# A change to a kernel

A Trainium2 kernel in Tile. Each change is traced through the code before it is run; then its result is given, and at the end why.

## The inputs

From the reference program:

~~~python
D_MODEL = 1024
BATCH = 1
SEQ = 128
DEPTH = 4
DEC_BATCH = 1
DEC_SEQ = 256
PAST_LEN = 128
GRID_W = 64
N_MIXERS = 3
N_LRU_LAYERS = (DEPTH + 2) // 3
N_SC_LAYERS = (DEPTH + 1) // 3
N_POOL_LAYERS = DEPTH // 3
D_RNN = D_MODEL
N_LRU_BLOCKS = 16
LRU_BLOCK = D_RNN // N_LRU_BLOCKS
LRU_CONV_W = 4
LRU_PAD_L = 2
LRU_PAD_R = 1
LRU_C = 8.0
SC_CONV_W = 3
POOL_WINDOWS = (2, 4, 8, 16)
N_POOL_GROUPS = 4
POOL_GROUP = D_MODEL // N_POOL_GROUPS
D_FF = 4 * D_MODEL
ALPHA = (2.0 * DEPTH) ** 0.25
BETA = (8.0 * DEPTH) ** -0.25
LN_EPS = 1e-5
kernel_name = 'hybrid_rglru_shortconv_pool_diffusion_step'
_drawn_inputs = setup_inputs
def setup_inputs(seed: int = 0) -> dict:
    key = jax.random.key(seed)
    ks = jax.random.split(key, 32)
    f32 = jnp.float32
    def nrm(k, shape, s):
        return jax.random.normal(k, shape, f32) * s
    u = jax.random.uniform(ks[20], (N_LRU_LAYERS, 2, D_RNN), f32, minval=0.9, maxval=0.999)
    sig = u ** (1.0 / LRU_C)
    lam = jnp.log(sig) - jnp.log1p(-sig)
    return {
        'x_prompt': nrm(ks[0], (BATCH, SEQ, D_MODEL), 1.0),
        'x_sample': nrm(ks[1], (DEC_BATCH, DEC_SEQ, D_MODEL), 1.0),
        'state_lru': nrm(ks[2], (DEC_BATCH, N_LRU_LAYERS, 2, D_RNN), 0.5),
        'c': nrm(ks[3], (DEC_BATCH, D_MODEL), 1.0),
        'c_ctx': nrm(ks[4], (D_MODEL,), 1.0),
        'w_mod': nrm(ks[5], (DEPTH, D_MODEL, 6 * D_MODEL), D_MODEL ** -0.5),
        'b_mod': nrm(ks[6], (DEPTH, 6 * D_MODEL), 0.02),
        'ln_g': 1.0 + nrm(ks[7], (DEPTH, 2, D_MODEL), 0.02),
        'ln_b': nrm(ks[8], (DEPTH, 2, D_MODEL), 0.02),
        'mlp_w1': nrm(ks[9], (DEPTH, D_MODEL, D_FF), D_MODEL ** -0.5),
        'mlp_b1': nrm(ks[10], (DEPTH, D_FF), 0.02),
        'mlp_w2': nrm(ks[11], (DEPTH, D_FF, D_MODEL), BETA * D_FF ** -0.5),
        'mlp_b2': nrm(ks[12], (DEPTH, D_MODEL), 0.02),
        'lru_w_in': nrm(ks[13], (N_LRU_LAYERS, D_MODEL, 2 * D_RNN), D_MODEL ** -0.5),
        'lru_conv_w': nrm(ks[14], (N_LRU_LAYERS, LRU_CONV_W, D_RNN), LRU_CONV_W ** -0.5),
        'lru_conv_b': nrm(ks[15], (N_LRU_LAYERS, D_RNN), 0.02),
        'lru_w_a': nrm(ks[16], (N_LRU_LAYERS, 2, N_LRU_BLOCKS, LRU_BLOCK, LRU_BLOCK), LRU_BLOCK ** -0.5),
        'lru_b_a': nrm(ks[17], (N_LRU_LAYERS, 2, D_RNN), 0.02),
        'lru_w_x': nrm(ks[18], (N_LRU_LAYERS, 2, N_LRU_BLOCKS, LRU_BLOCK, LRU_BLOCK), LRU_BLOCK ** -0.5),
        'lru_b_x': nrm(ks[19], (N_LRU_LAYERS, 2, D_RNN), 0.02),
        'lru_lambda': lam,
        'lru_w_out': nrm(ks[21], (N_LRU_LAYERS, D_RNN, D_MODEL), BETA * D_RNN ** -0.5),
        'sc_w_in': nrm(ks[22], (N_SC_LAYERS, D_MODEL, 3 * D_MODEL), D_MODEL ** -0.5),
        'sc_conv_w': nrm(ks[23], (N_SC_LAYERS, SC_CONV_W, D_MODEL), SC_CONV_W ** -0.5),
        'sc_w_out': nrm(ks[24], (N_SC_LAYERS, D_MODEL, D_MODEL), BETA * D_MODEL ** -0.5),
        'pool_w': nrm(ks[25], (N_POOL_LAYERS, N_POOL_GROUPS, POOL_GROUP, POOL_GROUP), BETA * POOL_GROUP ** -0.5),
        'pool_scale': 1.0 + nrm(ks[26], (N_POOL_LAYERS, D_MODEL), 0.1),
    }
def setup_inputs(seed=0):
    import zlib
    import numpy as np
    out = dict(_drawn_inputs(seed))
    spreads = {}
    factors = {'mlp_b1': 4.834, 'mlp_b2': 3.475, 'lru_b_a': 8.0, 'lru_b_x': 8.0, 'pool_scale': 3.84}
    for name, (base, spread) in spreads.items():
        noise = np.random.default_rng([zlib.crc32(name.encode()), seed]).standard_normal(out[name].shape)
        drawn = base * np.exp(spread * noise) if base else spread * noise
        out[name] = __import__('jax').numpy.asarray(drawn.astype(out[name].dtype))
    for name, factor in factors.items():
        out[name] = (out[name] * factor).astype(out[name].dtype)
    return out
~~~

## The kernel

This version passes the check below. Parts that the changes do not touch are left out, as marked.

~~~python
import heapq
import math
from contextlib import ExitStack
import numpy as np
import concourse.bass as bass
import concourse.tile as tile
from concourse import mybir
from concourse._compat import with_exitstack
F32 = mybir.dt.float32
F32R = mybir.dt.float32r
I32 = mybir.dt.int32
AF = mybir.ActivationFunctionType
ALU = mybir.AluOpType
P = 128
D = 1024
C = D // P
DEPTH = 4
TP = 128
TS = 256
T = TP + TS
DFF = 4 * D
ALPHA = (2.0 * DEPTH) ** 0.25
LN_EPS = 1e-5
GRID_W = 64
WINDOWS = (2, 4, 8, 16)
CONDS = ((0, TP), (TP, T))
LG = 388
LB = 392
LRU_SEG = ((0, TP, 0), (TP + 3, TP + 3 + TS, TP))
SCB = T + 3
PG = T + 8
PBUF = T + 24
BLK = 16
def ktouter(ms, kts):
    return [(k, m) for k in kts for m in ms]
def mouter(ms, kts):
    return [(k, m) for m in ms for k in kts]
# ... lines 38 to 41 left out
ORD_LIN = ktouter([8, 9, 0, 1], K8) + mouter([10, 11, 2, 3, 12, 13, 4, 5, 14, 15, 6, 7], K8)
ORD_LOUT = (
# ... lines 44 to 51 left out
SC_M = [m for c in range(8) for m in (8 + c, 16 + c, c)]
ORD_SCIN = ktouter(SC_M[:4], K8) + mouter(SC_M[4:], K8)
ORD_OUT = mouter(range(8), K8)
ORD_POOL = [(2 * g + k, 2 * g + m) for g in range(4) for m in range(2) for k in range(2)]
PCOLS = {}
_n = 0
for _name, _w in (
# ... lines 59 to 70 left out
    ("lam", 2 * C * 2),
    ("edge", 2 * C * 2 * 3),
    ("h0b", 2 * C),
    ("scw", C * 3),
    ("psc", C * 2),
):
    PCOLS[_name] = (_n, _n + _w)
    _n += _w
NPAR = _n
NEARLY = PCOLS["pos"][1]
RAW_BUFS = 4
W_BUFS = 4
@with_exitstack
def backbone_kernel(ctx, tc, xT, inv, par, wmod0, wmod, w1, w2, lin, lgate, lout, scin, scout, poolw, y_out, st_out):
    nc = tc.nc
    act, vec, gp, pe = nc.scalar, nc.vector, nc.gpsimd, nc.tensor
    const = ctx.enter_context(tc.tile_pool(name="const", bufs=1))
    rawp = ctx.enter_context(tc.tile_pool(name="rawp", bufs=RAW_BUFS))
    wp = ctx.enter_context(tc.tile_pool(name="wp", bufs=W_BUFS))
    hidp = ctx.enter_context(tc.tile_pool(name="hidp", bufs=16))
    hp = ctx.enter_context(tc.tile_pool(name="hp", bufs=8))
    tmpp = ctx.enter_context(tc.tile_pool(name="tmpp", bufs=9))
    psp = ctx.enter_context(tc.tile_pool(name="psp", bufs=7, space=bass.MemoryType.PSUM))
    psg = ctx.enter_context(tc.tile_pool(name="psg", bufs=1, space=bass.MemoryType.PSUM))
    uid = [0]
    def nm(s):
        uid[0] += 1
        return f"{s}_{uid[0]}"
    def acc():
        return psp.tile([P, 512], F32, tag="acc", name=nm("acc"))
    def tmp(n=T):
        return tmpp.tile([P, LB], F32, tag="tmp", name=nm("tmp"))[:, :n]
    def cst(n, name, dt=F32):
        return const.tile([P, n], dt, tag=name, name=name)
    items = []
    def X(fn):
        items.append(("x", fn))
    def G(ap, fn):
        items.append(("g", ap, fn))
    def W(ap, tiles):
        raw = ["raw", ap, (len(tiles) + 7) // 8]
        for i in range(0, len(tiles), 8):
            items.append(("w", raw, i // 8, tiles[i : i + 8]))
    def SPLIT(*ks):
        items.append(("s", ks))
    tickno = [0]
    heap = []
    seq = [0]
    def defer(n, fn):
        seq[0] += 1
        heapq.heappush(heap, (tickno[0] + n, seq[0], fn))
    def tick():
        tickno[0] += 1
        while heap and heap[0][0] <= tickno[0]:
            heapq.heappop(heap)[2]()
    def flush():
        while heap:
            heapq.heappop(heap)[2]()
    def mm3(ps, hi, lo, xs, first, last, lazy=None):
        xhi, xlo = xs
        pe.matmul(ps, lhsT=hi, rhs=xhi, start=first, stop=False)
        pe.matmul(ps, lhsT=lo, rhs=xhi, start=False, stop=False)
        late = lambda: pe.matmul(ps, lhsT=hi, rhs=xlo, start=False, stop=last)
        if lazy is None:
            late()
        else:
            lazy.append(late)
    def linear(blocks, order, rhs, n, done, kt, wide=0):
        open_ = {}
        lazy, fin = [], []
        def make(i, k, m):
            def f(hi, lo):
                if m not in open_:
                    open_[m] = [acc(), 0]
                ps, cnt = open_[m]
                mm3(ps[:, :n], hi, lo, rhs(k), cnt == 0, cnt == kt - 1, lazy if i < wide else None)
                open_[m][1] += 1
                if cnt == kt - 1:
                    del open_[m]
                    fin.append((m, ps))
                if i >= wide or i % 4 == 3:
                    for g in lazy:
                        g()
                    lazy.clear()
                    for a in fin:
                        done(*a)
                    fin.clear()
            return f
        for i in range(0, len(order), BLK):
            W(blocks[i // BLK], [make(i + t, k, m) for t, (k, m) in enumerate(order[i : i + BLK])])
    def split_hi_lo(src, hi, lo, on_lo=None):
        act.activation(hi, src, AF.Copy)
        (on_lo or vec).tensor_tensor(lo, src, hi.bitcast(F32), op=ALU.subtract)
    par_e = cst(NEARLY, "par_e")
    par_t = cst(NPAR, "par")
    def pv(name):
        a, b = PCOLS[name]
        return par_t[:, a:b]
    ones_s = cst(P, "ones_s")
    ones_m = cst(P, "ones_m")
    sil = const.tile([P, C, 32], F32, tag="sil", name="sil")
    sth = cst(C * 2, "sth")
    ag = cst(DEPTH * 2 * C * 2, "ag")
    ab = cst(DEPTH * 2 * C * 2, "ab")
# ... lines 175 to 181 left out
    ssb = cst(T, "ssb")
    lruA, lruB = cst(2 * LB, "lruA"), cst(2 * LB, "lruB")
    Xt = [cst(T, f"X{c}") for c in range(C)]
    modT = {}
    comb = {}
    def lnv(t, l, j):
        o = (l * 2 + j) * C * 2
        return t[:, o : o + C * 2]
    def col(t, c, k):
        i = 2 * c + k
        return t[:, i : i + 1]
    def lru_col(t, j, c, d):
        i = (j * C + c) * 2 + d
        return t[:, i : i + 1]
# ... lines 196 to 200 left out
        vec.tensor_scalar(sth, sth, 1.0, 0.5, op0=ALU.add, op1=ALU.mult)
# ... lines 202 to 220 left out
        vec.tensor_tensor(y, y, lam, op=ALU.max)
        vec.tensor_scalar(y, y, 85.0, -1.0, op0=ALU.min, op1=ALU.mult)
        vec.tensor_scalar(n, y, 1.4426950408889634, mag, op0=ALU.mult, op1=ALU.add)
# ... lines 224 to 229 left out
        vec.tensor_scalar(e.bitcast(I32), n.bitcast(I32), 23, None, op0=ALU.logical_shift_left)
        stt(e, q, 1.0, e, op0=ALU.add, op1=ALU.mult)
        vec.tensor_scalar(q, e, 2.0, None, op0=ALU.add)
        vec.reciprocal(q, q)
        vec.tensor_tensor(r, e, q, op=ALU.mult)
        vec.tensor_tensor(s2, r, r, op=ALU.mult)
# ... lines 236 to 242 left out
        vec.tensor_scalar(c8q, y, 2.0, None, op0=ALU.mult)
    gps = [None]
    def gemv(l, u):
        def chunk(k):
            def f(raw):
                if k == 0:
                    gps[0] = psg.tile([P, 512], F32, tag="g", name=nm("g"))
                for j in range(4):
                    pe.matmul(
                        gps[0][32 * j : 32 * j + 32, :],
                        lhsT=sil[:, k, :],
                        rhs=raw[:, 512 * j : 512 * j + 512],
                        start=(k == 0),
                        stop=(k == C - 1),
                        tile_position=(0, 32 * j),
                    )
                if k == C - 1:
                    finish(l, u)
            return f
        return [(wmod[l, u, k], chunk(k)) for k in range(C)]
    def finish(l, u):
        m = const.tile([P, 32], F32, tag=f"m{l % 2}{u}", name=f"m{l}{u}")
# ... lines 265 to 276 left out
        def ct(s):
            return const.tile([P, n2], F32, tag=f"{s}{l % 2}", name=f"{s}{l}")
# ... lines 279 to 307 left out
    first_mod = const.tile([P, 32], F32, tag="m00", name="m00")
    first_ps = [None]
    def gemv_first(h):
        def chunk(k):
            def f(raw):
                if k == 0:
                    first_ps[0] = acc()
                for i in range(2):
                    for j in range(4):
                        pe.matmul(
                            first_ps[0][32 * j : 32 * j + 32, :256],
                            lhsT=sil[:, 2 * k + i, :],
                            rhs=raw[:, 1024 * i + 256 * j : 1024 * i + 256 * j + 256],
                            start=(k == 0 and i == 0),
                            stop=(k == 3 and i == 1),
                            tile_position=(0, 32 * j),
                        )
                if k == 3:
                    t = tmp(256)
                    vec.transpose(t, first_ps[0][:, :256])
                    sel = lambda x: x.rearrange("p (s c k) -> p s c k", s=2, k=2)[:, :, 4 * h : 4 * h + 4, :]
                    o = PCOLS["bmod0"][0]
                    vec.tensor_tensor(
                        sel(first_mod),
                        t.rearrange("p (s c k) -> p s c k", s=2, k=32)[:, :, :, 0:2],
                        sel(par_e[:, o : o + 32]),
                        op=ALU.add,
                    )
                    one = first_mod[:, 16 + 8 * h : 24 + 8 * h]
                    vec.tensor_scalar(one, one, 1.0, None, op0=ALU.add)
            return f
        return [(wmod0[h, k], chunk(k)) for k in range(4)]
    gq = []
    for l in range(DEPTH):
        for u in range(3):
            if l or u:
                gq.extend(gemv(l, u))
    gpos = [0]
    def GV(n):
        for _ in range(n):
            if gpos[0] < len(gq):
                G(*gq[gpos[0]])
                gpos[0] += 1
    def spread(start, n):
        n = min(n, len(gq) - gpos[0])
        body = items[start:]
        del items[start:]
        at = [(i + 1) * len(body) // (n + 1) for i in range(n)]
        for i, it in enumerate(body):
            while at and at[0] <= i:
                at.pop(0)
                GV(1)
            items.append(it)
        GV(len(at))
    hcur = {}
    def resid(c, ps, g, segs=((0, TP, 0), (TP, T, TP))):
        for k, (a, b, o) in enumerate(segs):
            n = b - a
            vec.scalar_tensor_tensor(
                Xt[c][:, o : o + n], ps[:, a:b], col(g, c, k), Xt[c][:, o : o + n], op0=ALU.mult, op1=ALU.add
            )
    def ln_evac(idx, segs=((0, TP, 0), (TP, T, TP)), s2eng=None):
        sq = {}
        held = []
        s2eng = s2eng or gp
        def done(c, ps):
            resid(c, ps, comb["g", idx], segs)
            if c == 0:
                def shift():
                    pss = acc()
                    pe.matmul(pss[:, :T], lhsT=ones_s, rhs=Xt[0], start=True, stop=True)
                    act.activation(ssb, pss[:, :T], AF.Copy)
                    for i in range(C):
                        gp.tensor_tensor(Xt[i], Xt[i], ssb, op=ALU.subtract)
                    sq[0] = tmp()
                    act.activation(sq[0], Xt[0], AF.Square)
                    for i in held:
                        stat(i)
                    held.clear()
                defer(3, shift)
            elif 0 in sq:
                stat(c)
            else:
                held.append(c)
        def stat(c):
            sq[c] = tmp()
            act.activation(sq[c], Xt[c], AF.Square)
            if c == 1:
                gp.tensor_tensor(s1t, Xt[0], Xt[1], op=ALU.add)
                s2eng.tensor_tensor(s2t, sq[0], sq[1], op=ALU.add)
            elif c < 7:
                gp.tensor_tensor(s1t, s1t, Xt[c], op=ALU.add)
                s2eng.tensor_tensor(s2t, s2t, sq[c], op=ALU.add)
            else:
                hcur["sq7"] = sq[7]
        return done
    def ln_tail(idx, dst, n_pre=2, n_post=4):
        GV(n_pre)
        def stats():
            m1, m2 = acc(), acc()
            hcur["m"] = (m1, m2)
            pe.matmul(m1[:, :T], lhsT=ones_m, rhs=s1t, start=True, stop=False)
            pe.matmul(m2[:, :T], lhsT=ones_m, rhs=s2t, start=True, stop=False)
            pe.matmul(m1[:, :T], lhsT=ones_m, rhs=Xt[7], start=False, stop=True)
            pe.matmul(m2[:, :T], lhsT=ones_m, rhs=hcur["sq7"], start=False, stop=True)
        X(stats)
        GV(n_post)
        def tail():
            m1, m2 = (t[:, :T] for t in hcur["m"])
            msq, v, y0, w, r = tmp(), tmp(), tmp(), tmp(), tmp()
            def cen(c):
                vec.tensor_tensor(Xt[c], Xt[c], m1, op=ALU.subtract)
            act.activation(msq, m1, AF.Square)
            cen(0)
            vec.scalar_tensor_tensor(v, m2, LN_EPS, msq, op0=ALU.add, op1=ALU.subtract)
            act.activation(y0, v, AF.Abs_reciprocal_sqrt)
            cen(1)
            vec.tensor_tensor(w, v, y0, op=ALU.mult)
            vec.scalar_tensor_tensor(w, w, -0.5, y0, op0=ALU.mult, op1=ALU.mult)
            vec.scalar_tensor_tensor(r, w, 1.5, y0, op0=ALU.add, op1=ALU.mult)
            fin = None
            for c in range(C):
                vec.tensor_tensor(Xt[c], Xt[c], r, op=ALU.mult)
                nxt = dst(c)
                if 1 < c + 2 < C:
                    cen(c + 2)
                if fin:
                    fin()
                fin = nxt
            fin()
        X(tail)
    def mod_h(c, src, gg, bb, out, offs=((0, TP), (TP, T)), on_vec=False):
        for k, (a, b) in enumerate(CONDS):
            o = offs[k][0]
            if on_vec:
                vec.tensor_scalar(
                    out[:, o : o + b - a], src[:, a:b], col(gg, c, k), col(bb, c, k), op0=ALU.mult, op1=ALU.add
                )
            else:
                act.activation(
                    out[:, o : o + b - a], src[:, a:b], AF.Identity, bias=col(bb, c, k), scale=col(gg, c, k)
                )
    def new_h(c, h):
        t = hp.tile([P, 2 * T], F32R, tag="h", name=nm("h"))
        hcur[c] = (t[:, :T], t[:, T:])
        act.activation(t[:, :T], h, AF.Copy)
        return lambda: vec.tensor_tensor(t[:, T:], h, t[:, :T].bitcast(F32), op=ALU.subtract)
    def to_h(idx, kind):
        def dst(c):
            gg, bb = comb["h", idx]
            if kind == "pool":
                mod_h(c, Xt[c], gg, bb, pool_buf[c], offs=((8, 0), (16 + TP, 0)))
                fin = pool_stage(c)
            else:
                h = tmp()
                mod_h(c, Xt[c], gg, bb, h, on_vec=(c == 0))
                fin = new_h(c, h)
            l, j = divmod(idx - 1, 2)
            g = lnv(ag, l, j)
            if j == 0:
                xb = comb["xb", idx]
                for k, (a, b) in enumerate(CONDS):
                    gp.tensor_scalar(
                        Xt[c][:, a:b], Xt[c][:, a:b], col(g, c, k), col(xb, c, k), op0=ALU.mult, op1=ALU.add
                    )
            else:
                xb = lnv(ab, l, j)
                gp.tensor_scalar(Xt[c], Xt[c], col(g, c, 0), col(xb, c, 0), op0=ALU.mult, op1=ALU.add)
            return fin
        return dst
    def final_y(c):
        g, b = lnv(pv("lng"), DEPTH - 1, 1), lnv(pv("lnb"), DEPTH - 1, 1)
        act.activation(Xt[c], Xt[c], AF.Identity, bias=col(b, c, 0), scale=col(g, c, 0))
        nc.sync.dma_start(y_out[c], Xt[c])
        return lambda: None
    hrhs = lambda k: hcur[k]
    hid = {}
    def hslot(m, n=T):
        t = hidp.tile([P, 2 * LB], F32R, tag="hid", name=nm("hid"))
        hid[m] = (t[:, :n], t[:, n : 2 * n])
        return hid[m]
    def hraw():
        return hidp.tile([P, 2 * LB], F32, tag="hid", name=nm("hidf"))
    hidrhs = lambda k: hid[k % 16]
    def mlp(l, ng=0):
        start = len(items)
        def up(m, ps):
            i = PCOLS["b1"][0] + l * 32 + m
            r, q = tmp(), tmp()
            hi, lo = hslot(m % 16)
            act.activation(r, ps[:, :T], AF.Relu, bias=par_t[:, i : i + 1])
            act.activation(hi, r, AF.Square)
            vec.tensor_tensor(q, r, r, op=ALU.mult)
            vec.tensor_tensor(lo, q, hi.bitcast(F32), op=ALU.subtract)
        def down0(m, ps):
            resid(m, ps, comb["g", 2 * l + 1])
        linear([w1[l, i] for i in range(8)], ORD_W1A, hrhs, T, up, 8, wide=32)
        linear([w2[l, i] for i in range(8)], ORD_W2[0], hidrhs, T, down0, 16)
        linear([w1[l, 8 + i] for i in range(8)], ORD_W1B, hrhs, T, up, 8)
        linear([w2[l, 8 + i] for i in range(8)], ORD_W2[1], hidrhs, T, ln_evac(2 * l + 1), 16)
        spread(start, ng)
    def lru(l, j, ng):
        S = {}
        ring = [0]
        def alloc():
            S["y"] = [hslot(c) for c in range(C)]
            S["ring"] = [hraw() for _ in range(8)] + [lruA, lruB]
            S["rec"] = [const.tile([P, LB], F32, tag=f"rec{i}", name=nm("rec")) for i in range(2)]
            for t in S["rec"]:
                gp.memset(t[:, 0:2], 0.0)
                gp.memset(t[:, 130:133], 0.0)
                gp.memset(t[:, 389:391], 0.0)
        def buf():
            ring[0] += 1
            return S["ring"][ring[0] % len(S["ring"])][:, : 2 * LG]
        def rec_done(c, ps):
# ... lines 524 to 526 left out
            xc = const.tile([P, LG], F32, tag=f"xc{c % 4}", name=nm("xc"))
# ... lines 528 to 538 left out
            t = const.tile([P, 2 * LG], F32R, tag=f"xs{c % 3}", name=nm("xs"))
# ... lines 540 to 547 left out
        def gates(g):
            def make(i):
                c, d, k = 2 * g + i // 4, (i // 2) % 2, i % 2
                def f(hi, lo):
                    if i % 4 == 0:
                        S["tr", c], S["ti", c] = buf(), buf()
                    ps = acc()[:, :LG]
                    mm3(ps, hi, lo, S["xs", c], True, True)
                    dst = S[("tr", "ti")[k], c][:, d * LG : (d + 1) * LG]
                    act.activation(dst, ps, AF.Tanh, scale=0.5, bias=lru_col((bah, bxh)[k], j, c, d))
                    if i == 7:
                        chain(g)
                return f
            W(lgate[j, g], [make(i) for i in range(8)])
# ... lines 562 to 581 left out
            def s_sqrt(c):
                act.activation(S["tau", c], S["tau", c], AF.Sqrt, scale=0.25)
                gp.tensor_tensor(S["ti", c], S["ti", c], S["tau", c], op=ALU.mult)
# ... lines 585 to 612 left out
            def s_y(c):
                gg = S["gg", c]
                vec.scalar_tensor_tensor(gg, gg, 0.5, S["hs", c], op0=ALU.mult, op1=ALU.mult)
                hi, lo = S["y"][c]
                split_hi_lo(gg, hi, lo)
# ... lines 618 to 629 left out
        def gate_done(c, ps):
            ps = ps[:, :T]
            q, t = tmp(), tmp()
            gg = const.tile([P, T], F32, tag=f"gg{c % 4}", name=nm("gg"))
# ... lines 634 to 636 left out
            def poly():
                vec.tensor_scalar(q, q, k0 * 0.044715, k0, op0=ALU.mult, op1=ALU.add)
                vec.tensor_tensor(q, q, ps, op=ALU.mult)
# ... lines 640 to 642 left out
        def in_done(m, ps):
            (rec_done if m >= 8 else gate_done)(m % 8, ps)
        def cut(n):
            out = part[: n]
            del part[:n]
            items.extend(out)
        X(alloc)
        start = len(items)
        linear([lin[j, i] for i in range(8)], ORD_LIN, hrhs, T, in_done, 8, wide=32)
        part = items[start:]
        del items[start:]
        cut(5)
        gates(0)
# ... lines 656 to 660 left out
        gates(3)
        spread(start + 4, ng)
        linear([lout[j, i] for i in range(4)], ORD_LOUT, lambda k: S["y"][k], T, ln_evac(2 * l, s2eng=vec), 8)
    def short_conv(l, ng=0):
        start = len(items)
        S = {}
        def alloc():
            S["y"] = [hslot(c) for c in range(C)]
            S["buf"] = [hraw() for _ in range(2)]
            S["cv"] = [hraw() for _ in range(2)]
            for t in S["buf"]:
                gp.memset(t[:, 0:1], 0.0)
                gp.memset(t[:, 129:130], 0.0)
                gp.memset(t[:, 386:387], 0.0)
        X(alloc)
        def done(m, ps):
            kind, c = divmod(m, 8)
            ps = ps[:, :T]
            buf, cv = S["buf"][c % 2], S["cv"][c % 2]
            if kind == 1:
                t = tmp()
                S["c", c] = t
                act.activation(t, ps, AF.Copy)
            elif kind == 2:
                t = S["c", c]
                for a, b, o in ((0, TP, 1), (TP, T, 2)):
                    vec.tensor_tensor(buf[:, a + o : b + o], t[:, a:b], ps[:, a:b], op=ALU.mult)
                w = PCOLS["scw"][0] + c * 3
                n = T + 1
                vec.tensor_scalar(cv[:, :n], buf[:, 0:n], par_t[:, w : w + 1], None, op0=ALU.mult)
                for k in range(1, 3):
                    vec.scalar_tensor_tensor(
                        cv[:, :n], buf[:, k : k + n], par_t[:, w + k : w + k + 1], cv[:, :n], op0=ALU.mult, op1=ALU.add
                    )
            else:
                t = tmp()
                for a, b, o in ((0, TP, 0), (TP, T, 1)):
                    vec.tensor_tensor(t[:, a:b], cv[:, a + o : b + o], ps[:, a:b], op=ALU.mult)
                hi, lo = S["y"][c]
                split_hi_lo(t, hi, lo)
        linear([scin[i] for i in range(12)], ORD_SCIN, hrhs, T, done, 8, wide=32)
        linear([scout[i] for i in range(4)], ORD_OUT, lambda k: S["y"][k], T, ln_evac(2 * l), 8)
        spread(start, ng)
    pool_buf = {}
    pinv = {}
    pool_w = []
    wi = [0]
    def pool_alloc():
        t = hraw()
        pinv["a"] = t
        t2 = hraw()
        pinv["b"] = t2
        pool_w[:] = [hraw() for _ in range(2)]
        nc.sync.dma_start(t, inv[:, : 2 * LB])
        nc.sync.dma_start(t2, inv[:, 2 * LB :])
        for c in range(C):
            b = hraw()
            pool_buf[c] = b[:, :PBUF]
            gp.memset(b[:, 0:8], 0.0)
            gp.memset(b[:, 8 + TP : 16 + TP], 0.0)
            gp.memset(b[:, PBUF - 8 : PBUF], 0.0)
    def pool_stage(c):
        g = c // 2
        win = WINDOWS[g]
        b = pool_buf[c]
        t = b
        n = PBUF
        w = 1
        while w < win:
            n -= w
            t2 = pool_w[wi[0] % 2]
            wi[0] += 1
            vec.tensor_tensor(t2[:, :n], t[:, :n], t[:, w : w + n], op=ALU.add)
            t = t2
            w *= 2
        o = 8 - win // 2
        iv = pinv["ab"[g // 2]][:, (g % 2) * LB : (g % 2 + 1) * LB]
        dd = tmp(PG)
        vec.tensor_tensor(dd, t[:, o : o + PG], iv, op=ALU.mult)
        vec.tensor_tensor(dd, dd, b[:, 8 : 8 + PG], op=ALU.subtract)
        hh = hp.tile([P, 2 * LB], F32R, tag="h", name=nm("h"))
        hcur[c] = (hh[:, :PG], hh[:, LB : LB + PG])
        act.activation(hh[:, :PG], dd, AF.Copy)
        return lambda: vec.tensor_tensor(
            hh[:, LB : LB + PG], dd, hh[:, :PG].bitcast(F32), op=ALU.subtract
        )
    def pool_mix(l):
        linear(
            [poolw],
            ORD_POOL,
            hrhs,
            PG,
            ln_evac(2 * l, segs=((0, TP, 0), (TP + 8, PG, TP)), s2eng=vec),
            2,
        )
    def first(h):
        p0 = PCOLS["pos"][0]
        view = lambda c: Xt[c][:, TP:].rearrange("p (r w) -> p r w", w=GRID_W)
        shp = [P, TS // GRID_W, GRID_W]
        fin = None
        for c in range(4 * h, 4 * h + 4):
            if h == 0:
                e = par_e[:, p0 + 4 * c : p0 + 4 * c + 4].unsqueeze(2)
            else:
                o = p0 + 16 + GRID_W * (c - 4)
                e = par_e[:, o : o + GRID_W].unsqueeze(1)
            vec.tensor_tensor(view(c), view(c), e.to_broadcast(shp), op=ALU.add)
        for c in range(4 * h, 4 * h + 4):
            t = tmp()
            mod_h(c, Xt[c], first_mod[:, 16:], first_mod[:, :16], t, on_vec=(c % 4 == 0))
            f = new_h(c, t)
            if fin:
                fin()
            fin = f
            gp.tensor_scalar(Xt[c], Xt[c], ALPHA, None, op0=ALU.mult)
        fin()
    def loads(*cs):
        for c in cs:
            nc.sync.dma_start(Xt[c], xT[c])
    for h in range(2):
# ... lines 781 to 785 left out
        else:
            G(*g[0])
            X(lambda: loads(*range(4, 8)))
            X(lambda: nc.sync.dma_start(par_t, par))
        for q in g[1:]:
            G(*q)
        X(lambda h=h: first(h))
        SPLIT(*((0, 1), (2, 3, 4))[h])
        if h == 0:
            head = len(items)
    X(setup_late)
    tail0 = len(items)
    lru(0, 0, 16)
    move = [it for it in items[tail0:] if it[0] != "x"][:2]
    for it in move:
        items.remove(it)
    items[head:head] = move
    ln_tail(1, to_h(1, "mm"))
    mlp(0, 2)
    ln_tail(2, to_h(2, "mm"))
    short_conv(1, 10)
    ln_tail(3, to_h(3, "mm"))
    mlp(1, 12)
    X(pool_alloc)
    ln_tail(4, to_h(4, "pool"))
    pool_mix(2)
    ln_tail(5, to_h(5, "mm"))
    mlp(2, 2)
    ln_tail(6, to_h(6, "mm"))
    lru(3, 1, 10)
    ln_tail(7, to_h(7, "mm"))
    mlp(3)
    ln_tail(8, final_y)
    X(lambda: nc.sync.dma_start(st_out, st))
    LEAD = W_BUFS - 1
    halves = [it for it in items if it[0] == "w"]
    index = {id(it): k for k, it in enumerate(halves)}
    auto = 2
    order = []
    def want(k):
        if k < len(halves) and halves[k][2] == 0:
            order.append(halves[k][1])
    for it in items:
        if it[0] == "g":
            order.append(it)
# ... lines 831 to 835 left out
    raws = {}
    dptr = [0]
    def issue():
        if dptr[0] < len(order):
            it = order[dptr[0]]
            dptr[0] += 1
            t = rawp.tile([P, BLK * P], F32, tag="raw", name=nm("raw"))
            ap = it[1]
            nc.sync.dma_start(t[:, : ap.shape[-1]], ap)
            raws[id(it)] = t
    wt = {}
    split_done = set()
    def split_a(k):
        _, raw, i, _ = halves[k]
        hi = wp.tile([P, 1024], F32R, tag="whi", name=nm("whi"))
        lo = wp.tile([P, 1024], F32R, tag="wlo", name=nm("wlo"))
        wt[k] = (hi, lo)
        act.activation(hi, raws[id(raw)][:, i * 1024 : (i + 1) * 1024], AF.Copy)
    def split_b(k):
        _, raw, i, _ = halves[k]
        hi, lo = wt[k]
        vec.tensor_tensor(lo, raws[id(raw)][:, i * 1024 : (i + 1) * 1024], hi.bitcast(F32), op=ALU.subtract)
        split_done.add(k)
        if i + 1 == raw[2]:
            del raws[id(raw)]
            issue()
    if True:
        started = False
        for it in items:
            if it[0] == "x":
                it[1]()
                if not started:
                    for _ in range(RAW_BUFS):
                        issue()
                    started = True
            elif it[0] == "g":
                it[2](raws.pop(id(it)))
                issue()
                tick()
            elif it[0] == "s":
                for k in it[1]:
                    split_a(k)
                    split_b(k)
            else:
                k = index[id(it)]
                if k not in split_done:
                    raise RuntimeError("split order")
                if k >= auto and k + LEAD < len(halves):
                    defer(2, lambda kk=k + LEAD: split_a(kk))
                    defer(4, lambda kk=k + LEAD: split_b(kk))
                hi, lo = wt[k]
                for i, f in enumerate(it[3]):
                    s = slice(i * P, (i + 1) * P)
                    f(hi[:, s], lo[:, s])
                    tick()
        flush()
def _pack(w, order):
    k, m = w.shape
    t = w.reshape(k // P, P, m // P, P)
    kk = np.array([o[0] for o in order])
    mm = np.array([o[1] for o in order])
    a = t[kk, :, mm, :].reshape(len(order) // BLK, BLK, P, P)
    return np.ascontiguousarray(a.transpose(0, 2, 1, 3).reshape(len(order) // BLK, P, BLK * P))
def _fm(a):
    a = np.asarray(a)
    return np.moveaxis(a.reshape(a.shape[:-1] + (a.shape[-1] // P, P)), -1, 0)
def _dup(a):
    return np.repeat(a[..., None], 2, axis=-1)
def _flat(a):
    return np.ascontiguousarray(a).reshape(P, -1)
def _pos_embed():
    nf = D // 4
    freq = np.exp(np.float32(-math.log(10000.0)) * np.arange(nf, dtype=np.float32) / np.float32(nf))
    out = []
    for n in (TS // GRID_W, GRID_W):
        ang = np.arange(n).astype(np.float32)[:, None] * freq
        e = np.concatenate([np.sin(ang), np.cos(ang)], axis=-1).astype(np.float32)
        out.append(_fm(e).transpose(0, 2, 1).reshape(P, -1))
    return np.concatenate(out, axis=1)
def _inv_counts():
    out = np.zeros((4, LB), np.float32)
    for g, w in enumerate(WINDOWS):
        for n, o in ((TP, 0), (TS, TP + 8)):
            t = np.arange(n)
            cnt = np.clip(t + w - w // 2, 0, n) - np.clip(t - w // 2, 0, n)
            out[g, o : o + n] = np.float32(1.0) / cnt.astype(np.float32)
    return np.ascontiguousarray(np.broadcast_to(out.reshape(1, -1), (P, 4 * LB)))
def _layout(i):
    a = {k: np.asarray(v) for k, v in i.items()}
    f = np.float32
    r = {}
    x = np.concatenate([a["x_prompt"][0], a["x_sample"][0]], axis=0)
    r["xT"] = np.ascontiguousarray(x.T).reshape(C, P, T)
    r["inv"] = _inv_counts()
    par = np.zeros((P, NPAR), f)
    def put(name, v):
        s, e = PCOLS[name]
        par[:, s:e] = _flat(v)
    put("cond", np.stack([_fm(a["c_ctx"]), _fm(a["c"][0])], axis=-1))
    put("bmod", _dup(_fm(a["b_mod"])))
    put("bmod0", _dup(_fm(a["b_mod"][0, : 2 * D])))
    put("pos", _pos_embed())
    put("lng", _dup(_fm(a["ln_g"])))
    put("lnb", _dup(_fm(a["ln_b"])))
    put("b1", _fm(a["mlp_b1"]))
    put("b2", _dup(_fm(a["mlp_b2"])))
    put("cw", _fm(a["lru_conv_w"]).transpose(0, 1, 3, 2))
    put("cb", _fm(a["lru_conv_b"]))
    put("ba", _fm(a["lru_b_a"]).transpose(0, 1, 3, 2))
    put("bx", _fm(a["lru_b_x"]).transpose(0, 1, 3, 2))
    put("lam", _fm(a["lru_lambda"]).transpose(0, 1, 3, 2))
    s0 = _fm(a["state_lru"][0])
    edge = np.zeros((P, 2, C, 2, 3), f)
    edge[:, :, :, 0, 2] = s0[:, :, 0, :]
    put("edge", edge)
    put("h0b", s0[:, :, 1, :])
    put("scw", _fm(a["sc_conv_w"][0]).transpose(0, 2, 1))
    put("psc", _dup(_fm(a["pool_scale"][0])))
    r["par"] = par
    wm = a["w_mod"].reshape(DEPTH, C, P, 3, 2, C, 4, 32).transpose(0, 3, 1, 2, 6, 4, 5, 7)
    r["wmod"] = np.ascontiguousarray(wm).reshape(DEPTH, 3, C, P, 2048)
    w0 = wm[0, 0].reshape(4, 2, P, 4, 2, 2, 4, 32).transpose(5, 0, 2, 1, 3, 4, 6, 7)
    r["wmod0"] = np.ascontiguousarray(w0).reshape(2, 4, P, 2048)
    r["w1"] = np.stack([_pack(w, ORD_W1A + ORD_W1B) for w in a["mlp_w1"]])
    r["w2"] = np.stack([_pack(w, ORD_W2[0] + ORD_W2[1]) for w in a["mlp_w2"]])
    r["lin"] = np.stack([_pack(w, ORD_LIN) for w in a["lru_w_in"]])
    lg = np.zeros((2, 4, P, 2, 2, 2, P), f)
    for q, name in enumerate(("lru_w_a", "lru_w_x")):
        w = a[name].reshape(2, 2, 4, 2, 2, 64, 64)
        for b in range(2):
            lg[:, :, b * 64 : b * 64 + 64, :, :, q, b * 64 : b * 64 + 64] = w[:, :, :, :, b].transpose(0, 2, 4, 3, 1, 5)
    r["lgate"] = lg.reshape(2, 4, P, 1024)
    r["lout"] = np.stack([_pack(w, ORD_LOUT) for w in a["lru_w_out"]])
    r["scin"] = _pack(a["sc_w_in"][0], ORD_SCIN)
    r["scout"] = _pack(a["sc_w_out"][0], ORD_OUT)
    pw = np.zeros((D, D), f)
    for g in range(4):
        pw[g * 256 : g * 256 + 256, g * 256 : g * 256 + 256] = a["pool_w"][0, g]
    r["poolw"] = _pack(pw, ORD_POOL)[0]
    return r
_INS = ["xT", "inv", "par", "wmod0", "wmod", "w1", "w2", "lin", "lgate", "lout", "scin", "scout", "poolw"]
def _build(arrays):
    import concourse.bacc as _bacc
    nc = _bacc.Bacc("TRN2", target_bir_lowering=False, num_devices=1, dynamic_dma_scratch_size=1024)
    args = [
        nc.dram_tensor(f"in_{n}", arrays[f"in_{n}"].shape, F32, kind="ExternalInput").ap() for n in _INS
    ]
    args.append(nc.dram_tensor("out_y", (C, P, T), F32, kind="ExternalOutput").ap())
    args.append(nc.dram_tensor("out_st", (P, 32), F32, kind="ExternalOutput").ap())
    with tile.TileContext(nc) as tc:
        backbone_kernel(tc, *args)
    return nc
def kernel(**inputs):
# ... lines 989 to 1001 left out
~~~

## The check

Each version is built for the chip and then run in the instruction-level simulator with its race detector on. The run must end, and the outputs must be finite and agree with the reference within bounds. A version can fail by a data race, a semaphore race, a deadlock, NaN or inf, wrong values, a read of memory that it has not written, or a refusal by the build. The simulator fills memory that was never written with NaN and refuses most reads of bytes that still belong to an earlier tile. Tile gives a tile its slot at its first write; tiles of one tag take their slots in the order in which the code first writes them, while other ready work may be reordered; a deadlock over slots is found when the kernel is built. The race detector takes semaphore waits and drains, with what follows from them, as order. Queue order serves between TensorE's matmuls and transposes, except in the row-tile case below; on another engine it does not order a compute instruction's write after an earlier compute instruction's read, whatever the distance. It also counts as data races, when nothing orders them, two engines on one PSUM bank and 32-partition quadrant, reads included; two matmuls from different row tiles of one tiling mode into one bank and quadrant; and two Pool instructions in which different Q7 cores both read or both write the same 16 partitions, the cores being counted from each operand's start partition. A wait on an engine's compute instruction covers its earlier compute instructions. Most reads of SBUF or PSUM bytes last written under another tensor's name are refused, padding included.

## Change 1, to the kernel above

~~~diff
--- before.py
+++ after.py
@@ -73,6 +73,7 @@
     ("h0b", 2 * C),
     ("scw", C * 3),
     ("psc", C * 2),
+    ("pedge", 64),
 ):
     PCOLS[_name] = (_n, _n + _w)
     _n += _w
@@ -81,14 +82,14 @@
 RAW_BUFS = 4
 W_BUFS = 4
 @with_exitstack
-def backbone_kernel(ctx, tc, xT, inv, par, wmod0, wmod, w1, w2, lin, lgate, lout, scin, scout, poolw, y_out, st_out):
+def backbone_kernel(ctx, tc, xT, par, wmod0, wmod, w1, w2, lin, lgate, lout, scin, scout, poolw, y_out, st_out):
     nc = tc.nc
     act, vec, gp, pe = nc.scalar, nc.vector, nc.gpsimd, nc.tensor
     const = ctx.enter_context(tc.tile_pool(name="const", bufs=1))
     rawp = ctx.enter_context(tc.tile_pool(name="rawp", bufs=RAW_BUFS))
     wp = ctx.enter_context(tc.tile_pool(name="wp", bufs=W_BUFS))
     hidp = ctx.enter_context(tc.tile_pool(name="hidp", bufs=16))
-    hp = ctx.enter_context(tc.tile_pool(name="hp", bufs=8))
+    hp = ctx.enter_context(tc.tile_pool(name="hp", bufs=1))
     tmpp = ctx.enter_context(tc.tile_pool(name="tmpp", bufs=9))
     psp = ctx.enter_context(tc.tile_pool(name="psp", bufs=7, space=bass.MemoryType.PSUM))
     psg = ctx.enter_context(tc.tile_pool(name="psg", bufs=1, space=bass.MemoryType.PSUM))
@@ -135,11 +136,13 @@
             late()
         else:
             lazy.append(late)
-    def linear(blocks, order, rhs, n, done, kt, wide=0):
+    def linear(blocks, order, rhs, n, done, kt, wide=0, before=None):
         open_ = {}
         lazy, fin = [], []
         def make(i, k, m):
             def f(hi, lo):
+                if before:
+                    before(i)
                 if m not in open_:
                     open_[m] = [acc(), 0]
                 ps, cnt = open_[m]
@@ -348,6 +351,10 @@
             if gpos[0] < len(gq):
                 G(*gq[gpos[0]])
                 gpos[0] += 1
+    def parking(back):
+        fetch, use = park()
+        items.insert(len(items) - back, ("x", fetch))
+        return use
     def spread(start, n):
         n = min(n, len(gq) - gpos[0])
         body = items[start:]
@@ -366,7 +373,7 @@
             vec.scalar_tensor_tensor(
                 Xt[c][:, o : o + n], ps[:, a:b], col(g, c, k), Xt[c][:, o : o + n], op0=ALU.mult, op1=ALU.add
             )
-    def ln_evac(idx, segs=((0, TP, 0), (TP, T, TP)), s2eng=None):
+    def ln_evac(idx, segs=((0, TP, 0), (TP, T, TP)), s2eng=None, late=False):
         sq = {}
         held = []
         s2eng = s2eng or gp
@@ -377,7 +384,7 @@
                     pss = acc()
                     pe.matmul(pss[:, :T], lhsT=ones_s, rhs=Xt[0], start=True, stop=True)
                     act.activation(ssb, pss[:, :T], AF.Copy)
-                    for i in range(C):
+                    for i in range(1 if late else C):
                         gp.tensor_tensor(Xt[i], Xt[i], ssb, op=ALU.subtract)
                     sq[0] = tmp()
                     act.activation(sq[0], Xt[0], AF.Square)
@@ -390,6 +397,8 @@
             else:
                 held.append(c)
         def stat(c):
+            if late:
+                (vec if c == 7 else gp).tensor_tensor(Xt[c], Xt[c], ssb, op=ALU.subtract)
             sq[c] = tmp()
             act.activation(sq[c], Xt[c], AF.Square)
             if c == 1:
@@ -401,8 +410,7 @@
             else:
                 hcur["sq7"] = sq[7]
         return done
-    def ln_tail(idx, dst, n_pre=2, n_post=4):
-        GV(n_pre)
+    def ln_tail(idx, dst, parked=None, ng=4, lazy=False):
         def stats():
             m1, m2 = acc(), acc()
             hcur["m"] = (m1, m2)
@@ -411,30 +419,37 @@
             pe.matmul(m1[:, :T], lhsT=ones_m, rhs=Xt[7], start=False, stop=True)
             pe.matmul(m2[:, :T], lhsT=ones_m, rhs=hcur["sq7"], start=False, stop=True)
         X(stats)
-        GV(n_post)
+        if parked:
+            X(parked)
+        GV(ng)
         def tail():
             m1, m2 = (t[:, :T] for t in hcur["m"])
             msq, v, y0, w, r = tmp(), tmp(), tmp(), tmp(), tmp()
             def cen(c):
                 vec.tensor_tensor(Xt[c], Xt[c], m1, op=ALU.subtract)
             act.activation(msq, m1, AF.Square)
-            cen(0)
             vec.scalar_tensor_tensor(v, m2, LN_EPS, msq, op0=ALU.add, op1=ALU.subtract)
             act.activation(y0, v, AF.Abs_reciprocal_sqrt)
+            cen(0)
             cen(1)
             vec.tensor_tensor(w, v, y0, op=ALU.mult)
             vec.scalar_tensor_tensor(w, w, -0.5, y0, op0=ALU.mult, op1=ALU.mult)
             vec.scalar_tensor_tensor(r, w, 1.5, y0, op0=ALU.add, op1=ALU.mult)
-            fin = None
-            for c in range(C):
+            hold = [None]
+            def chunk(c):
                 vec.tensor_tensor(Xt[c], Xt[c], r, op=ALU.mult)
                 nxt = dst(c)
                 if 1 < c + 2 < C:
                     cen(c + 2)
-                if fin:
-                    fin()
-                fin = nxt
-            fin()
+                if hold[0]:
+                    hold[0]()
+                hold[0] = nxt
+                if c == C - 1:
+                    nxt()
+            hcur["chunk"] = chunk
+            if not lazy:
+                for c in range(C):
+                    chunk(c)
         X(tail)
     def mod_h(c, src, gg, bb, out, offs=((0, TP), (TP, T)), on_vec=False):
         for k, (a, b) in enumerate(CONDS):
@@ -447,11 +462,33 @@
                 act.activation(
                     out[:, o : o + b - a], src[:, a:b], AF.Identity, bias=col(bb, c, k), scale=col(gg, c, k)
                 )
-    def new_h(c, h):
-        t = hp.tile([P, 2 * T], F32R, tag="h", name=nm("h"))
-        hcur[c] = (t[:, :T], t[:, T:])
-        act.activation(t[:, :T], h, AF.Copy)
-        return lambda: vec.tensor_tensor(t[:, T:], h, t[:, :T].bitcast(F32), op=ALU.subtract)
+    def h_pair(c, n):
+        if c == 0:
+            hcur["t"] = hp.tile([P, C * 2 * LB], F32R, tag="h", name=nm("h"))
+        t = hcur["t"][:, c * 2 * LB : (c + 1) * 2 * LB]
+        hcur[c] = (t[:, :n], t[:, LB : LB + n])
+        return hcur[c]
+    def new_h(c, h, n=T, lo_eng=None):
+        hi, lo = h_pair(c, n)
+        act.activation(hi, h, AF.Copy)
+        return lambda: (lo_eng or vec).tensor_tensor(lo, h, hi.bitcast(F32), op=ALU.subtract)
+    def park(n=3):
+        todo = gq[gpos[0] : gpos[0] + n]
+        gpos[0] += len(todo)
+        def fetch():
+            if not todo:
+                return
+            t = hp.tile([P, C * 2 * LB], F32, tag="h", name=nm("park"))
+            for i, q in enumerate(todo):
+                v = t[:, i * BLK * P : (i + 1) * BLK * P]
+                nc.sync.dma_start(v, q[0])
+                parked.append((q[1], v))
+        def use():
+            for f, v in parked:
+                f(v)
+            parked.clear()
+        parked = []
+        return fetch, use
     def to_h(idx, kind):
         def dst(c):
             gg, bb = comb["h", idx]
@@ -506,6 +543,7 @@
         linear([w1[l, 8 + i] for i in range(8)], ORD_W1B, hrhs, T, up, 8)
         linear([w2[l, 8 + i] for i in range(8)], ORD_W2[1], hidrhs, T, ln_evac(2 * l + 1), 16)
         spread(start, ng)
+        return parking(12)
     def lru(l, j, ng):
         S = {}
         ring = [0]
@@ -661,6 +699,7 @@
         gates(3)
         spread(start + 4, ng)
         linear([lout[j, i] for i in range(4)], ORD_LOUT, lambda k: S["y"][k], T, ln_evac(2 * l, s2eng=vec), 8)
+        return parking(6)
     def short_conv(l, ng=0):
         start = len(items)
         S = {}
@@ -701,18 +740,16 @@
         linear([scin[i] for i in range(12)], ORD_SCIN, hrhs, T, done, 8, wide=32)
         linear([scout[i] for i in range(4)], ORD_OUT, lambda k: S["y"][k], T, ln_evac(2 * l), 8)
         spread(start, ng)
+        return parking(6)
     pool_buf = {}
-    pinv = {}
-    pool_w = []
-    wi = [0]
+    pool_t = {}
     def pool_alloc():
-        t = hraw()
-        pinv["a"] = t
-        t2 = hraw()
-        pinv["b"] = t2
-        pool_w[:] = [hraw() for _ in range(2)]
-        nc.sync.dma_start(t, inv[:, : 2 * LB])
-        nc.sync.dma_start(t2, inv[:, 2 * LB :])
+        pool_t["one"] = hraw()
+        pool_t["cs"] = [hraw() for _ in range(2)]
+        pool_t["s"] = [hraw() for _ in range(2)]
+        gp.memset(pool_t["one"][:, :PBUF], 1.0)
+        for t in pool_t["cs"]:
+            gp.memset(t[:, 0:1], 0.0)
         for c in range(C):
             b = hraw()
             pool_buf[c] = b[:, :PBUF]
@@ -723,36 +760,40 @@
         g = c // 2
         win = WINDOWS[g]
         b = pool_buf[c]
-        t = b
-        n = PBUF
-        w = 1
-        while w < win:
-            n -= w
-            t2 = pool_w[wi[0] % 2]
-            wi[0] += 1
-            vec.tensor_tensor(t2[:, :n], t[:, :n], t[:, w : w + n], op=ALU.add)
-            t = t2
-            w *= 2
+        s, cs = pool_t["s"][c % 2], pool_t["cs"][c % 2]
         o = 8 - win // 2
-        iv = pinv["ab"[g // 2]][:, (g % 2) * LB : (g % 2 + 1) * LB]
-        dd = tmp(PG)
-        vec.tensor_tensor(dd, t[:, o : o + PG], iv, op=ALU.mult)
-        vec.tensor_tensor(dd, dd, b[:, 8 : 8 + PG], op=ALU.subtract)
-        hh = hp.tile([P, 2 * LB], F32R, tag="h", name=nm("h"))
-        hcur[c] = (hh[:, :PG], hh[:, LB : LB + PG])
-        act.activation(hh[:, :PG], dd, AF.Copy)
-        return lambda: vec.tensor_tensor(
-            hh[:, LB : LB + PG], dd, hh[:, :PG].bitcast(F32), op=ALU.subtract
+        if win == 2:
+            vec.tensor_tensor(s[:, :PG], b[:, o : o + PG], b[:, o + 1 : o + 1 + PG], op=ALU.add)
+        elif win == 4:
+            n = PBUF - 1
+            vec.tensor_tensor(cs[:, 1 : 1 + n], b[:, :n], b[:, 1 : 1 + n], op=ALU.add)
+            vec.tensor_tensor(s[:, :PG], cs[:, 1 + o : 1 + o + PG], cs[:, 3 + o : 3 + o + PG], op=ALU.add)
+        else:
+            vec.tensor_tensor_scan(
+                cs[:, 1 : 1 + PBUF], pool_t["one"][:, :PBUF], b, 0.0, op0=ALU.mult, op1=ALU.add
+            )
+            vec.tensor_tensor(s[:, :PG], cs[:, o + win : o + win + PG], cs[:, o : o + PG], op=ALU.subtract)
+        e0 = PCOLS["pedge"][0] + 16 * g
+        edge = par_t[:, e0 : e0 + 16].rearrange("p (a b) -> p a b", b=8)
+        for at, step in ((0, TP - 8), (TP + 8, TS - 8)):
+            v = s[:, at : at + 2 * step].rearrange("p (a b) -> p a b", b=step)[:, :, 0:8]
+            vec.tensor_tensor(v, v, edge, op=ALU.mult)
+        vec.scalar_tensor_tensor(
+            s[:, :PG], s[:, :PG], 1.0 / win, b[:, 8 : 8 + PG], op0=ALU.mult, op1=ALU.subtract
         )
-    def pool_mix(l):
+        return new_h(c, s[:, :PG], PG, lo_eng=gp)
+    def pool_mix(l, ng):
+        start = len(items)
         linear(
             [poolw],
             ORD_POOL,
             hrhs,
             PG,
-            ln_evac(2 * l, segs=((0, TP, 0), (TP + 8, PG, TP)), s2eng=vec),
+            ln_evac(2 * l, segs=((0, TP, 0), (TP + 8, PG, TP)), s2eng=vec, late=True),
             2,
+            before=lambda i: [hcur["chunk"](2 * (i // 4) + q) for q in range(2)] if i % 4 == 0 else None,
         )
+        spread(start, ng)
     def first(h):
         p0 = PCOLS["pos"][0]
         view = lambda c: Xt[c][:, TP:].rearrange("p (r w) -> p r w", w=GRID_W)
@@ -795,27 +836,27 @@
             head = len(items)
     X(setup_late)
     tail0 = len(items)
-    lru(0, 0, 16)
+    use = lru(0, 0, 20)
     move = [it for it in items[tail0:] if it[0] != "x"][:2]
     for it in move:
         items.remove(it)
     items[head:head] = move
-    ln_tail(1, to_h(1, "mm"))
-    mlp(0, 2)
-    ln_tail(2, to_h(2, "mm"))
-    short_conv(1, 10)
-    ln_tail(3, to_h(3, "mm"))
-    mlp(1, 12)
+    ln_tail(1, to_h(1, "mm"), use)
+    use = mlp(0, 0)
+    ln_tail(2, to_h(2, "mm"), use)
+    use = short_conv(1, 6)
+    ln_tail(3, to_h(3, "mm"), use)
+    use = mlp(1, 5)
     X(pool_alloc)
-    ln_tail(4, to_h(4, "pool"))
-    pool_mix(2)
+    ln_tail(4, to_h(4, "pool"), use, lazy=True)
+    pool_mix(2, 5)
     ln_tail(5, to_h(5, "mm"))
-    mlp(2, 2)
-    ln_tail(6, to_h(6, "mm"))
-    lru(3, 1, 10)
-    ln_tail(7, to_h(7, "mm"))
-    mlp(3)
-    ln_tail(8, final_y)
+    use = mlp(2, 4)
+    ln_tail(6, to_h(6, "mm"), use)
+    use = lru(3, 1, 9)
+    ln_tail(7, to_h(7, "mm"), use)
+    use = mlp(3)
+    ln_tail(8, final_y, use)
     X(lambda: nc.sync.dma_start(st_out, st))
     LEAD = W_BUFS - 1
     halves = [it for it in items if it[0] == "w"]
@@ -859,36 +900,35 @@
         if i + 1 == raw[2]:
             del raws[id(raw)]
             issue()
-    if True:
-        started = False
-        for it in items:
-            if it[0] == "x":
-                it[1]()
-                if not started:
-                    for _ in range(RAW_BUFS):
-                        issue()
-                    started = True
-            elif it[0] == "g":
-                it[2](raws.pop(id(it)))
-                issue()
+    started = False
+    for it in items:
+        if it[0] == "x":
+            it[1]()
+            if not started:
+                for _ in range(RAW_BUFS):
+                    issue()
+                started = True
+        elif it[0] == "g":
+            it[2](raws.pop(id(it)))
+            issue()
+            tick()
+        elif it[0] == "s":
+            for k in it[1]:
+                split_a(k)
+                split_b(k)
+        else:
+            k = index[id(it)]
+            if k not in split_done:
+                raise RuntimeError("split order")
+            if k >= auto and k + LEAD < len(halves):
+                defer(2, lambda kk=k + LEAD: split_a(kk))
+                defer(4, lambda kk=k + LEAD: split_b(kk))
+            hi, lo = wt[k]
+            for i, f in enumerate(it[3]):
+                s = slice(i * P, (i + 1) * P)
+                f(hi[:, s], lo[:, s])
                 tick()
-            elif it[0] == "s":
-                for k in it[1]:
-                    split_a(k)
-                    split_b(k)
-            else:
-                k = index[id(it)]
-                if k not in split_done:
-                    raise RuntimeError("split order")
-                if k >= auto and k + LEAD < len(halves):
-                    defer(2, lambda kk=k + LEAD: split_a(kk))
-                    defer(4, lambda kk=k + LEAD: split_b(kk))
-                hi, lo = wt[k]
-                for i, f in enumerate(it[3]):
-                    s = slice(i * P, (i + 1) * P)
-                    f(hi[:, s], lo[:, s])
-                    tick()
-        flush()
+    flush()
 def _pack(w, order):
     k, m = w.shape
     t = w.reshape(k // P, P, m // P, P)
@@ -912,21 +952,20 @@
         e = np.concatenate([np.sin(ang), np.cos(ang)], axis=-1).astype(np.float32)
         out.append(_fm(e).transpose(0, 2, 1).reshape(P, -1))
     return np.concatenate(out, axis=1)
-def _inv_counts():
-    out = np.zeros((4, LB), np.float32)
+def _pool_edges():
+    out = np.ones((4, 2, 8), np.float32)
     for g, w in enumerate(WINDOWS):
-        for n, o in ((TP, 0), (TS, TP + 8)):
-            t = np.arange(n)
-            cnt = np.clip(t + w - w // 2, 0, n) - np.clip(t - w // 2, 0, n)
-            out[g, o : o + n] = np.float32(1.0) / cnt.astype(np.float32)
-    return np.ascontiguousarray(np.broadcast_to(out.reshape(1, -1), (P, 4 * LB)))
+        t = np.arange(TP)
+        cnt = np.clip(t + w - w // 2, 0, TP) - np.clip(t - w // 2, 0, TP)
+        f = np.float32(w) / cnt.astype(np.float32)
+        out[g, 0], out[g, 1] = f[:8], f[-8:]
+    return np.ascontiguousarray(np.broadcast_to(out.reshape(1, -1), (P, 64)))
 def _layout(i):
     a = {k: np.asarray(v) for k, v in i.items()}
     f = np.float32
     r = {}
     x = np.concatenate([a["x_prompt"][0], a["x_sample"][0]], axis=0)
     r["xT"] = np.ascontiguousarray(x.T).reshape(C, P, T)
-    r["inv"] = _inv_counts()
     par = np.zeros((P, NPAR), f)
     def put(name, v):
         s, e = PCOLS[name]
@@ -951,6 +990,7 @@
     put("h0b", s0[:, :, 1, :])
     put("scw", _fm(a["sc_conv_w"][0]).transpose(0, 2, 1))
     put("psc", _dup(_fm(a["pool_scale"][0])))
+    put("pedge", _pool_edges())
     r["par"] = par
     wm = a["w_mod"].reshape(DEPTH, C, P, 3, 2, C, 4, 32).transpose(0, 3, 1, 2, 6, 4, 5, 7)
     r["wmod"] = np.ascontiguousarray(wm).reshape(DEPTH, 3, C, P, 2048)
@@ -973,7 +1013,7 @@
         pw[g * 256 : g * 256 + 256, g * 256 : g * 256 + 256] = a["pool_w"][0, g]
     r["poolw"] = _pack(pw, ORD_POOL)[0]
     return r
-_INS = ["xT", "inv", "par", "wmod0", "wmod", "w1", "w2", "lin", "lgate", "lout", "scin", "scout", "poolw"]
+_INS = ["xT", "par", "wmod0", "wmod", "w1", "w2", "lin", "lgate", "lout", "scin", "scout", "poolw"]
 def _build(arrays):
     import concourse.bacc as _bacc
     nc = _bacc.Bacc("TRN2", target_bir_lowering=False, num_devices=1, dynamic_dma_scratch_size=1024)
~~~

### Trace

1. The hunks in order.
   - `PCOLS` gains `("pedge", 64)` in `par_t`, and the `inv` argument goes.
   - `hp` drops from `bufs=8` to `bufs=1`.
   - `linear` gains `before`, called first in each `f`.
   - `parking` inserts a fetch `back` items before the end.
   - `ln_evac` gains `late`, which moves the subtraction of `ssb` into `stat`.
   - `ln_tail` loses `GV(n_pre)`, gains `parked`, `ng` and `lazy`, and moves its loop body into `chunk(c)` with a `hold` cell.
   - `h_pair`, `new_h` and `park` share tag "h".
   - `mlp`, `lru` and `short_conv` return `parking(...)`.
   - `pool_alloc` and `pool_stage` use `one`, `cs`, `s`, a scan, and `new_h(..., lo_eng=gp)`.
   - `pool_mix` gets `late=True`, a `before` lambda and a spread.
   - The schedule counts change. The main loop is only dedented. `_pool_edges` replaces `_inv_counts`.

2. Space. The old "h" tag took 8 slots of 2·392·4 = 3136 B, so 25088 B. The new one takes one slot of 8·2·392·4 = 25088 B. `par_t` grows by 256 B and the parked tile shares the slot. Three parked chunks span 3·2048 = 6144 columns of 6272. Growth is small, so no sum is needed.

3. Does the single "h" slot deadlock? A fetch comes 12 items before the end of `mlp`, inside the 16 halves of `ORD_W2[1]`, which read `hidrhs`. In `lru` and `short_conv` it comes 6 before the end, inside the last 8 output halves, which read `S["y"]`. Every `hrhs` read therefore precedes the fetch. The next `h_pair(0, ...)` runs in `tail` or later, after `X(parked)` has issued the parked matmuls. The cycle is closed by that order.

4. Are the modulation chunks consumed in order and in time? `gq` holds 11·8 = 88.
   - `lru(0,0,20)` reaches 20, park 23, tail 27.
   - mlp(0): park 30, tail 34. `short_conv` 40, park 43, tail 47.
   - mlp(1) 52, park 55, tail 59. `pool_mix` 64, tail 68.
   - mlp(2) 72, park 75, tail 79. `lru(3)` 88, after which `park` has an empty `todo`.

   By the layout of `wmod`, the needs include 16 before tail 1, 24 before tail 2, 40 before tail 3, 48 before tail 4, 56 for `comb["g", 4]`, 64 before tail 5 and 72 before tail 6. All are met, taking `finish` (partly left out) to set `comb` for its unit. With five GVs over two halves, `spread` gives positions 0, 0, 1, 1, 1, so 64 falls before the last half.

5. PSUM under `lazy`. `m1` and `m2` stay open while the pool matmuls begin. Before `i=8` come accumulators for m = 0, 1, 2, 3 and `pss`, five more, making seven. At `i=8` `before` runs first and `chunk(5)` issues `cen(7)`, the last read of `m1`. `acc()` for m=4 follows, and `m2` was already read by `v`. Seven slots suffice.

6. Hid tiles: one `one`, two `cs`, two `s` and eight pool buffers make 13 of 16. `cs` column 0 is memset. The scan writes columns 1 to 408 of 784, and the highest slice read, for win=16, ends at 0+16+392 = 408. The `win == 4` branch reads to 3+6+392 = 401, within `n` = 407 written from 1. The `edge` views reach 632 columns at most, but their `[:, :, 0:8]` elements lie below 392, where `s` is written. This is sound.

7. The lazy chunks against the matmuls that read them. `chunk` runs `nxt = dst(c)`, then `if hold[0]: hold[0]()`, then `hold[0] = nxt`, and calls `nxt()` itself only for c = 7. For the pool, `dst(c)` returns the lambda of `new_h`, which alone writes `lo`: `(lo_eng or vec).tensor_tensor(lo, h, hi.bitcast(F32), op=ALU.subtract)`. Thus `lo` of chunk c is issued inside `chunk(c+1)`.

8. First trip by hand. At `i=0`, `before` calls `chunk(0)` and `chunk(1)`. The first writes hi 0 and holds lo 0. The second writes hi 1, issues lo 0 and holds lo 1. Nothing has yet issued lo 1. `ORD_POOL` begins (0,0), (1,0), (0,1), (1,1). At `i=0` k=0: both hi and lo exist. At `i=1` k=1: `mm3` takes `xhi, xlo = hcur[1]`.

9. Could the read of `xlo` be deferred past the write? `late` is put off only with `lazy if i < wide else None`, and `pool_mix` passes no `wide`, so it is 0 and `late()` runs at once. `before` acts only when `i % 4 == 0`, so `chunk(2)`, which would issue lo 1, first runs at `i=4`. The matmuls at `i=1` and `i=3` read lo 1 before its write stands in the program.

10. What do those bytes hold? lo 1 occupies columns 784+392 = 1176 to 1567 of the new `h` tile. The slot's previous tenant is the tile fetched near the end of mlp(1), named "park", which wrote columns 0 to 6143. The new name has written hi 0, lo 0 and hi 1 only. Tile's dependency tracking sees the later gp write as a write after a read, so it is held behind the matmul; reordering cannot rescue it. The simulator refuses this read of bytes belonging to the earlier tile.

11. The same holds in a middle trip: `before` at `i=4` makes lo 1 and lo 2, while k=3 at `i=5` wants lo 3, issued by `chunk(4)` at `i=8`. At `i=12`, `chunk(7)` calls its own `nxt()`, so only the last group is complete. In the eager tails all eight chunks run before any matmul, so `hold` does no harm there.

12. Remaining places. With `late`, `shift` subtracts `ssb` from `Xt[0]` only, and each `stat(c)` follows `resid(c)`, so every chunk is shifted once before its square. `r` keeps one of nine `tmp` slots to `i=12` while the squares are released progressively. The Trainium skill's rule that GpSimd cannot access PSUM is respected: the new gp `lo` reads the SBUF tile `s`.

13. Weighing: one fault was found, certain on every schedule, at the first pool group: lo of chunk 1 is read before any write under its tile's name. Earlier layers appear sound and the build has no evident cause to refuse. The forecast is a refused read of another tile's data in the pool mix.

Verdict before the run: it reads memory that it has not written, or goes out of bounds (chance of passing: 4 in 100).

### Result

The version read memory that it had not written, or went out of bounds.

~~~text
RuntimeError: Attempt to read data for sbuf tensor h_1154_7927 (id: 1008) accessed memory that's potentially conflicting with
  - park_1085_7436 (line 481, id: 945)
~~~

## Trying a fix

Steps 8 to 10 found this: `h_1154_7927` (id 1008) is the pool tile in the single `hp` slot, `park_1085_7436` (line 481, id 945) its previous tenant. Each odd lazy chunk must issue its held `lo` at once; `chunk` knows `lazy`, so the flush belongs there.

~~~diff
--- before.py
+++ after.py
@@ -445,6 +445,7 @@
                     hold[0]()
                 hold[0] = nxt
-                if c == C - 1:
+                if c == C - 1 or (lazy and c % 2 == 1):
                     nxt()
+                    hold[0] = None
             hcur["chunk"] = chunk
             if not lazy:
~~~

Each `before` call ends on an odd chunk, so both `lo` writes of a group now precede its four matmuls at all four groups, and clearing `hold` prevents a second write. Eager tails keep their order. No tile or slot is added. The remaining risk is a wrong value in the scan or edge factors, or a race later in the kernel, which the refused read kept from being checked; the slices and counts agree by hand, so passing is likely. Chance of passing: 88 in 100.

The patched version passed the check.

The run confirms that each pool group's `lo` halves now stand before the group's matmuls, and that the scan and edge factors keep the outputs within bounds; the patched version was not run on a chip. The patch cures the fault and gives up only the one-chunk delay of `lo` on lazy odd chunks; even chunks keep it. `hold[0] = None` was not tested alone. A group is four `mm3` calls, which is twelve matmuls, and only four of the sixteen `before` calls run chunks.

## Why change 1 failed

The deciding rule is the checker's: most reads of SBUF or PSUM bytes last written under another tensor's name are refused, this matmul's among them. A write that comes after the read in program order cannot serve it. The earlier kernel held `lo` back too, but the closing `fin()` of its eager loop ran before `pool_mix` began. The code's order would harm a chip too: stale modulation weights would enter the product (not run).

The trace in hindsight. Steps 7 to 10 decided it, and they hold: lo 1 stays in `hold`, and `late()` is not deferred because `wide` is 0. The message confirms the tenant named in step 10.

The build of change 1, which reached the simulator, settles the doubts of steps 3, 5, 6 and 12 on slots, those in PSUM included; the patched version, which differs only in the flush inside `chunk`, settles in the simulator those on the scan. Step 4 rested partly on the left-out `finish`; the pass bears its counts out as far as these inputs show. No second fault appeared.

To carry over. When an eager loop that issues one write an iteration late is split into groups run on demand, check that the last member of every group, and not only of the whole loop, has its held write issued before the first read of what it writes.
